# A change to a kernel

A Trainium2 kernel in Tile. Each change is traced through the code before it is run; then its result is given, and at the end why.

## The inputs

From the reference program:

~~~python
D_MODEL = 1024
BATCH = 1
SEQ = 512
DEPTH = 2
CTX_LEN = 256
GRID_W = 64
N_MIXERS = 4
MLP_HIDDEN = 4 * D_MODEL
N_MOD = 6
NORM_EPS = 1e-6
NEG_INF = -1e30
ATTN_HEADS = 16
ATTN_KV_HEADS = 4
ATTN_GROUP = ATTN_HEADS // ATTN_KV_HEADS
HEAD_DIM = D_MODEL // ATTN_HEADS
WINDOW = 128
ATTN_BLOCK = 128
ROPE_BASE = 10000.0
ROPE_AXIS_DIM = HEAD_DIM // 2
ROPE_FREQS = ROPE_AXIS_DIM // 2
GLA_HEADS = 4
GLA_KEY_DIM = D_MODEL // 2
GLA_VAL_DIM = D_MODEL
GLA_DK = GLA_KEY_DIM // GLA_HEADS
GLA_DV = GLA_VAL_DIM // GLA_HEADS
GLA_GATE_RANK = 16
GLA_TAU = 16.0
SCAN_CHUNK = 64
RWKV_HEAD_SIZE = 64
RWKV_HEADS = D_MODEL // RWKV_HEAD_SIZE
RWKV_DECAY_RANK = 64
RWKV_AAA_RANK = 64
RWKV_GATE_RANK = 128
RWKV_LN_EPS = 64e-5
L2_EPS = 1e-12
HGRN_EXPAND = 128
HGRN_HEADS = D_MODEL // HGRN_EXPAND
HGRN_FORGET_DIM = HGRN_HEADS * HGRN_EXPAND
HGRN_IN_DIM = D_MODEL // HGRN_HEADS
N_ATTN_LAYERS = (DEPTH + 3) // N_MIXERS
N_GLA_LAYERS = (DEPTH + 2) // N_MIXERS
DEPTH_2 = 1
CHUNK = 64
def setup_inputs(seed=0):
    out = dict(first_inputs(seed))
    for name, value in second_inputs(seed + 1).items():
        if name != "x":
            out[name + "_2"] = value
    return out
def setup_inputs(seed=0):
    import zlib
    import numpy as np
    out = dict(_drawn_inputs(seed))
    spreads = {}
    factors = {'g_post_mix': 3.098,
     'g_pre_mlp': 3.933,
     'g_post_mlp': 3.417,
     'attn_sink': 8.0,
     'gla_g_norm': 5.267,
     'mix_norm_gain_2': 5.508,
     'b_gate_2': 8.0,
     'q_gain_2': 8.0,
     'k_gain_2': 8.0,
     'rel_bias_2': 7.785,
     'ssm_lambda_re_2': 188.592,
     'ssm_lambda_im_2': 10.226,
     'ssm_log_step_2': 3.302,
     'ssm_b_re_2': 23.326,
     'ssm_b_im_2': 21.641,
     'ssm_c_re_2': 23.464,
     'ssm_c_im_2': 23.508,
     'b_glu_2': 36.629,
     'group_bias_2': 64.0,
     'expert_bias_2': 64.0,
     'ffn_norm_gain_2': 8.0}
    for name, (base, spread) in spreads.items():
        noise = np.random.default_rng([zlib.crc32(name.encode()), seed]).standard_normal(out[name].shape)
        drawn = base * np.exp(spread * noise) if base else spread * noise
        out[name] = jnp.asarray(drawn.astype(out[name].dtype))
    for name, factor in factors.items():
        out[name] = (out[name] * factor).astype(out[name].dtype)
    return out
~~~

## The kernel

This version passes the check below. Parts that the changes do not touch are left out, as marked.

~~~python
import math
from contextlib import ExitStack
import numpy as np
import concourse.bass as bass
import concourse.tile as tile
from concourse import mybir
from concourse.masks import make_identity
F32 = mybir.dt.float32
F32R = mybir.dt.float32r
BF = mybir.dt.bfloat16
I32 = mybir.dt.int32
U32 = mybir.dt.uint32
AF = mybir.ActivationFunctionType
ALU = mybir.AluOpType
AX = mybir.AxisListType
SP = mybir.EngineType.SP
P = 128
D = 1024
KC = 8
L = 512
NCTX = 256
NEG = -1e30
EPS = 1e-6
def _unit_in(w, c=256):
    k, n = w.shape
    return np.ascontiguousarray(
        w.reshape(k // P, P, n // c, c).transpose(2, 1, 0, 3).reshape(n // c, P, -1))
def _unit_out(w):
    k, n = w.shape
    return np.ascontiguousarray(
        w.reshape(k // 256, 2, P, n).transpose(0, 2, 1, 3).reshape(k // 256, P, -1))
def _cols(v):
    return np.ascontiguousarray(v.reshape(-1, P).T)
# ... lines 34 to 47 left out
    def __init__(self):
        self.parts, self.at, self.n = [], {}, 0
    def add(self, name, a):
        a = np.ascontiguousarray(a, np.float32).reshape(P, -1)
        self.at[name] = (self.n, a.shape[1])
        self.parts.append(a)
        self.n += a.shape[1]
    def array(self):
        return np.concatenate(self.parts, axis=1)
# ... lines 57 to 125 left out
class Kern:
    def __init__(self, tc, A, at):
        self.tc, self.nc, self.A, self.at = tc, tc.nc, A, at
        self.stack = ExitStack()
        e = self.stack.enter_context
        self.c = e(tc.tile_pool(name="const", bufs=1))
        self.w = e(tc.tile_pool(name="wstream", bufs=2))
        self.s = None
        self.t = e(tc.tile_pool(name="tiny", bufs=6))
        self.dram = e(tc.tile_pool(name="dram", bufs=1, space=bass.MemoryType.DRAM))
        self.p2 = e(tc.tile_pool(name="ps2", bufs=2, space=bass.MemoryType.PSUM))
        self.p1 = e(tc.tile_pool(name="ps1", bufs=4, space=bass.MemoryType.PSUM))
        nc = self.nc
        self.small = self.c.tile([P, A["small"].shape[1]], F32, name="small")
        nc.sync.dma_start(self.small, A["small"])
        self.ident = self.c.tile([P, P], F32, name="ident")
        make_identity(nc, self.ident)
        self.identb = self.c.tile([P, P], BF, name="identb")
# ... lines 144 to 146 left out
        self.mhalf = self.c.tile([P, 4], F32, name="mhalf")
        nc.vector.memset(self.mhalf, -0.5)
    def right(self, name, bufs=1):
        return self.tc.tile_pool(name=name, bufs=bufs, side=self.sides["right"])
    def left(self, name, bufs=1):
        return self.tc.tile_pool(name=name, bufs=bufs, side=self.sides["left"])
    def opened(self, pool):
        st = ExitStack()
        return st.enter_context(pool), st
    def scratch(self, side="right"):
        st = ExitStack()
        self.s = st.enter_context(self.tc.tile_pool(name="scratch", bufs=1, side=side))
        return st
    def residual(self, ctx):
        lat = self.stack.enter_context(self.left("xl"))
        return [(lat if i < 4 else ctx).tile([P, D], F32, name=self.nm("x")) for i in range(6)]
    def sm(self, name):
        a, n = self.at[name]
        return self.small[:, a:a + n]
    def nm(self, s):
        self.n += 1
        return f"{s}_{self.n}"
    def raw(self, ap, tag="raw"):
        r = self.w.tile([P, 2048], F32, tag=tag, name=self.nm("raw"))
        self.nc.sync.dma_start(r, ap)
        return r
    def unit(self, ap, r=None):
        r = self.raw(ap) if r is None else r
        hi = self.w.tile([P, 2048], F32R, tag="whi", name=self.nm("whi"))
        lo = self.w.tile([P, 2048], F32R, tag="wlo", name=self.nm("wlo"))
        self.nc.scalar.copy(hi, r)
        self.nc.vector.tensor_sub(lo, r, hi.bitcast(F32))
        return hi, lo
    def bank(self):
        return self.p1.tile([P, 512], F32, tag="b", name=self.nm("b"))
    def bank2(self):
        return self.p2.tile([P, 1024], F32, tag="b2", name=self.nm("b2"))
    def tiny(self, n, dt=F32):
        return self.t.tile([P, n], dt, tag=f"t{n}", name=self.nm("t"))
    def mm3(self, out, ah, al, bh, bl, start, stop):
        mm = self.nc.tensor.matmul
        mm(out, ah, bh, start=start, stop=False)
        mm(out, ah, bl, start=False, stop=False)
        mm(out, al, bh, start=False, stop=stop)
    def mm3s(self, outs, ah, al, bhs, bls, start, stop):
        mm = self.nc.tensor.matmul
        for o, b in zip(outs, bhs):
            mm(o, ah, b, start=start, stop=False)
        for o, b in zip(outs, bls):
            mm(o, ah, b, start=False, stop=False)
        for o, b in zip(outs, bhs):
            mm(o, al, b, start=False, stop=stop)
# ... lines 199 to 207 left out
        for _ in range(3):
# ... lines 209 to 212 left out
    def sumsq(self, x, n=D):
        ss = self.tiny(1)
        junk = self.s.tile([P, D], BF, tag="junk", name=self.nm("junk"))
        self.nc.scalar.activation(junk[:, :n], x, AF.Square, accum_out=ss)
        return ss
    def prenorm(self, x, scale, shift, h, col, wide=True):
# ... lines 219 to 221 left out
        xn = self.s.tile([P, D], F32, tag="xn", name=self.nm("xn"))
        nc.vector.tensor_scalar(xn, x, r, None, op0=ALU.mult)
        f = self.s.tile([P, KC, P], F32, tag="h", name=self.nm("h"))
# ... lines 225 to 239 left out
    def postnorm(self, x, y, gate):
        nc = self.nc
        ss2 = self.tiny(2)
        for n, b in enumerate(y):
            junk = self.s.tile([P, D], BF, tag="junk", name=self.nm("junk"))
# ... lines 245 to 248 left out
        for n, b in enumerate(y):
            d = slice(n * 512, n * 512 + 512)
            t = self.s.tile([P, 512], F32, tag="pn", name=self.nm("pn"), bufs=2)
            nc.vector.scalar_tensor_tensor(t, b, r, gate[:, d], op0=ALU.mult, op1=ALU.mult)
            nc.vector.tensor_add(x[:, d], x[:, d], t)
    def mod_init(self):
        nc = self.nc
        self.csil = self.c.tile([P, KC, 32], F32, name="csil")
        nc.vector.memset(self.csil, 0.0)
        nc.scalar.activation(self.csil[:, :, 0:2], self.sm("c").rearrange("p (k b) -> p k b", b=2), AF.Silu)
        self.modT = [self.c.tile([P, 48, 2], F32, name=f"modT{l}") for l in range(2)]
        self.aff = {}
    def mod_half(self, pool, l, m, half, tag="rows", raws=("raw", "raw"), own=None):
        nc = self.nc
        b = self.bank()
        for u in range(2):
            w = self.A[f"w_mod{l}"][4 * m + 2 * half + u]
            if own:
                r = own.tile([P, 2048], F32, tag="mraw", name=self.nm("raw"), bufs=4)
# ... lines 268 to 276 left out
        rows = pool.tile([P, 4, P], F32, tag=tag, name=self.nm("rows"), bufs=1)
# ... lines 278 to 287 left out
    def mod_affine(self, l, which, ks=slice(0, KC)):
        nc = self.nc
        m0 = 0 if which == "mix" else 3
        if (l, which) not in self.aff:
            self.aff[l, which] = [self.c.tile([P, 2, KC], F32, name=self.nm("aff")) for _ in range(2)]
        sc, sh = self.aff[l, which]
        gp = self.sm(f"g_pre_{which}{l}")
        at = lambda m: slice(8 * m + ks.start, 8 * m + ks.stop)
# ... lines 296 to 300 left out
    def mod_gate(self, l, which, b, pool):
        nc = self.nc
        m = 2 if which == "mix" else 5
        v = self.tiny(KC)
        nc.vector.tensor_mul(v, self.modT[l][:, 8 * m:8 * m + 8, b], self.sm(f"g_post_{which}{l}"))
        out = pool.tile([P, D], F32, tag=f"gate{b}", name=self.nm("gate"))
        ps = self.bank2()
        for k in range(KC):
            nc.tensor.matmul(ps[:, k * P:k * P + P], v[:, k:k + 1].to_broadcast([P, P]), self.ident,
                             start=True, stop=True)
        nc.scalar.copy(out, ps)
        return out
    def inproj(self, hs, unit, m, outs, kcs=KC):
        wh, wl = unit
        n = wh.shape[1] // kcs
        for kc in range(kcs):
            c = slice(kc * n + m * P, kc * n + m * P + P)
            self.mm3s(outs, wh[:, c], wl[:, c], [h[0][:, kc, :] for h in hs], [h[1][:, kc, :] for h in hs],
                      kc == 0, kc == kcs - 1)
    def natproj(self, h, t, unit, out, kcs=KC):
        wh, wl = unit
        n = wh.shape[1] // kcs
        d = slice(t * P, t * P + P)
        for kc in range(kcs):
            c = slice(kc * n, kc * n + n)
            self.mm3(out, h[0][:, kc, d], h[1][:, kc, d], wh[:, c], wl[:, c], kc == 0, kc == kcs - 1)
    def pair(self, pool, tag, shape):
        return tuple(pool.tile(shape, F32R, tag=tag + x, name=self.nm(tag)) for x in "hl")
def first_norm(K, h):
    nc, A = K.nc, K.A
    hi, lo = h
    K.mod_init()
    with K.left("start") as sp, K.scratch():
        xT = sp.tile([P, KC, NCTX + L], F32, name="xT")
        xs = []
        for i in range(6):
            xs.append(sp.tile([P, D], F32, tag="xi", name=K.nm("x"), bufs=6))
            nc.sync.dma_start(xs[i], A["ctx"][i] if i < 2 else A["x"][i - 2])
        def turned(i, x):
            r = K.rsqrt(K.sumsq(x), 1, D)
            nc.vector.tensor_scalar(x, x, r, None, op0=ALU.mult)
            b = K.bank2().rearrange("p (k t) -> p k t", k=KC)
            for kc in range(KC):
                nc.tensor.transpose(b[:, kc, :], x[:, kc * P:(kc + 1) * P], K.ident)
            nc.scalar.copy(xT[:, :, i * P:i * P + P], b)
        def affine(kc):
            f = xT[:, kc, :]
            nc.vector.tensor_scalar(f[:, :NCTX], f[:, :NCTX], sc[:, 1, kc:kc + 1], sh[:, 1, kc:kc + 1],
                                    op0=ALU.mult, op1=ALU.add)
            nc.scalar.activation(f[:, NCTX:], f[:, NCTX:], AF.Identity, scale=sc[:, 0, kc:kc + 1],
                                 bias=sh[:, 0, kc:kc + 1])
            nc.scalar.copy(hi[:, kc, :], f)
            nc.vector.tensor_sub(lo[:, kc, :], f, hi[:, kc, :].bitcast(F32))
# ... lines 354 to 366 left out
def layer0_attn(K):
    tc, nc, A = K.tc, K.nc, K.A
    st = ExitStack()
    rp = st.enter_context(K.right("rope"))
    rope = rp.tile([P, 2, L], F32, name="rope")
# ... lines 372 to 377 left out
    with ExitStack() as left:
        qp = left.enter_context(tc.tile_pool(name="qkv", bufs=1))
        Q = [qp.tile([P, NCTX + L], F32R, name=K.nm("Q")) for _ in range(16)]
        KH = [qp.tile([P, NCTX + L], F32R, name=K.nm("KH")) for _ in range(4)]
        KL = [qp.tile([P, NCTX + L], F32R, name=K.nm("KL")) for _ in range(4)]
        V = qp.tile([P, 6, 256], F32, name="v")
        mask = qp.tile([P, 2, P], BF, name="mask")
# ... lines 385 to 389 left out
        sk = qp.tile([P, 3, 16], BF, name="sk")
        sr = qp.tile([P, 16], F32, name="sr")
        sink3 = qp.tile([3, 16], BF, name="sink3")
        one3 = qp.tile([3, P], BF, name="one3")
# ... lines 394 to 401 left out
        with st:
            swap = [(i + 16) % 32 for i in range(32)]
            def qk_chunk(u, m, isq):
                b = K.bank2()
                K.inproj([hc, hl], u, m, [b[:, 0:NCTX], b[:, 512:1024]])
                s = 0.125 if isq else 1.0
                r = rp.tile([P, NCTX + L], F32, tag="r", name=K.nm("r"), bufs=2)
                t = rp.tile([P, L], F32, tag="rt", name=K.nm("rt"), bufs=2)
                nc.scalar.activation(r[:, :NCTX], b[:, :NCTX], AF.Copy, scale=s)
                nc.vector.stream_shuffle(t, b[:, 512:], swap)
                nc.vector.tensor_mul(t, t, rope[:, 1, :])
                nc.vector.scalar_tensor_tensor(r[:, NCTX:], b[:, 512:], s, rope[:, 0, :], op0=ALU.mult, op1=ALU.mult)
                nc.vector.scalar_tensor_tensor(r[:, NCTX:], t, s, r[:, NCTX:], op0=ALU.mult, op1=ALU.add)
                return r
# ... lines 416 to 437 left out
        K.ctx_pool, K.ctx_close = K.opened(K.right("xc"))
        K.opool = ExitStack()
        op = K.opool.enter_context(K.right("oT"))
        oc = op.tile([P, KC, NCTX], F32, name="oTc")
        ol = op.tile([P, KC, L], F32, name="oTl")
        mods = [(0, m, x) for m in (2, 3, 4, 5) for x in range(2)]
        mods += [(1, m, x) for m in (1, 0) for x in range(2)]
        with K.right("att", 2) as ap:
            def scores(qb, j):
# ... lines 447 to 455 left out
                if lat and j % 2 == 0:
                    three = K.w.tile([P, 2048], F32, tag="wlo", name=K.nm("p3"))[:, :1926]
                    three = three.rearrange("p (g n) -> p g n", g=3)
                for g in range(4):
                    h = 4 * j + g
                    S = K.bank2()
# ... lines 462 to 475 left out
                    elif lat or g % 2 == 0:
                        p = ap.tile([P, 642], F32, tag="p", name=K.nm("p"), bufs=10)
# ... lines 478 to 483 left out
                    yield
                done.append((qb, j, pr, den, [2 + w for w in range(w0, w1 + 1)] + [0, 1]))
            def values(*two):
                qb, j, _, _, tiles = two[0]
                nt = len(tiles)
                for _, _, _, den, _ in two:
                    nc.vector.reciprocal(den, den)
                O = K.bank()
                for c, kt in enumerate(tiles):
                    if c % 2 == 0:
                        n_t[0] += n_t[0] > 0
                        if n_t[0] % 3:
                            w = K.w.tile([P, 2048], F32, tag="whi", name=K.nm("pt"))
                        else:
                            w = ap.tile([P, 2048], F32, tag="pt", name=K.nm("pt"), bufs=1)
                    ts = []
                    for i, (_, _, pr, _, _) in enumerate(two):
                        T = K.bank()
                        for g in range(4):
                            nc.tensor.transpose(T[:, g * P:g * P + P], pr[g][:, c * P:c * P + P], K.ident)
                        x = (c % 2 * 2 + i) * 512
                        ts.append(w[:, x:x + 512])
                        if i:
                            nc.vector.tensor_copy(ts[i], T)
# ... lines 508 to 518 left out
                R = K.bank()
# ... lines 520 to 548 left out
def out_full(K, w_units, tiles, finish, side="right", pre=(), cut=KC - 1, loaded=None):
    nc = K.nc
    with K.tc.tile_pool(name="wres", bufs=1, side=K.sides[side]) as wp:
        def split(i, o, t):
            oh = wp.tile([P, KC, P], F32R, tag="oh", name=K.nm("oh"), bufs=2)
            ol = wp.tile([P, KC, P], F32R, tag="ol", name=K.nm("ol"), bufs=2)
            for kcs, x in o if isinstance(o, list) else [(slice(0, KC), o)]:
                nc.scalar.copy(oh[:, kcs], x[:, :, t * P:t * P + P])
                nc.vector.tensor_sub(ol[:, kcs], x[:, :, t * P:t * P + P], oh[:, kcs].bitcast(F32))
            return oh, ol
        us = [pre[u] if pre else K.unit(w_units[u]) for u in range(2)]
        now = split(*tiles[0])
        for u in range(2, 4):
            r = K.raw(w_units[u])
            hi, lo = (wp.tile([P, 2048], F32R, name=K.nm("wr")) for _ in range(2))
            nc.scalar.copy(hi, r)
            nc.vector.tensor_sub(lo, r, hi.bitcast(F32))
            us.append((hi, lo))
        us = [[x.rearrange("p (a b) -> p a b", a=2) for x in u] for u in us]
        if loaded:
            loaded()
        last = None
        for x, (i, _, _) in enumerate(tiles):
            oh, ol = now
            bs = [K.bank(), K.bank()]
            for kc in range(KC):
                wh, wl = us[kc // 2]
                n = [slice(0, 512), slice(512, 1024)]
                K.mm3s(bs, oh[:, kc, :], ol[:, kc, :], [wh[:, kc % 2, x] for x in n],
                       [wl[:, kc % 2, x] for x in n], kc == 0, kc == KC - 1)
                if kc == 0 and x + 1 < len(tiles):
                    now = split(*tiles[x + 1])
                if last and kc == cut:
# ... lines 582 to 584 left out
def mlp(K, l, hs, nts, finish, swap, side, split=False, filler=None):
    tc, nc, A = K.tc, K.nc, K.A
    NB = 16
    ntile = sum(nts)
    where = [(g, t) for g, n in enumerate(nts) for t in range(n)]
    with tc.tile_pool(name="mlp", bufs=1, side=side) as mp, tc.tile_pool(name="mlph", bufs=4, side=side) as hp:
        acc = [mp.tile([P, D], F32, name=K.nm("acc")) for _ in range(ntile)]
        hid = {}
        def first(b):
            u = K.unit(A[f"w_mlp_in{l}"][b])
            hid[b] = []
            for m in range(2):
# ... lines 597 to 604 left out
                for g, c, n, out in parts:
                    hh, hl = (x[:, c:c + n] for x in pairs[g])
                    f = hp.tile([P, nts[g] * P], F32, tag=f"hf{g}", name=K.nm("hf"), bufs=1)[:, :n]
# ... lines 608 to 610 left out
                    nc.vector.tensor_sub(hl, f, hh.bitcast(F32))
                hid[b].append(pairs)
        def second(blocks):
            us = [K.unit(A[f"w_mlp_out{l}"][b]) for b in blocks]
            ks = [(b, m) for b in blocks for m in range(2)]
            for i, (g, t) in enumerate(where):
                d = slice(t * P, t * P + P)
                bs = [K.bank(), K.bank()]
                for x, (b, m) in enumerate(ks):
# ... lines 620 to 622 left out
                    K.mm3s(bs, hh[:, d], hl[:, d], [wh[:, x] for x in n], [wl[:, x] for x in n],
                           x == 0, x == len(ks) - 1)
                for n in range(2):
                    a = acc[i][:, n * 512:n * 512 + 512]
                    if blocks[0] == 0:
                        nc.scalar.copy(a, bs[n])
                    else:
                        nc.vector.tensor_add(a, a, bs[n])
                if blocks[-1] == NB - 1 and i:
                    finish(i - 1, [acc[i - 1][:, :512], acc[i - 1][:, 512:]])
            if blocks[-1] == NB - 1:
                finish(i, [acc[i][:, :512], acc[i][:, 512:]])
        for b in range(NB):
            first(b)
            if 0 < b < NB - 1:
                second([b - 1])
            if filler and b == 1:
                z = hp.tile([P, nts[0] * P], F32, tag="hf0", name=K.nm("hf"), bufs=1)
# ... lines 641 to 644 left out
        swap()
        second([NB - 2, NB - 1])
def layer0(K):
    A = K.A
    oc, ol, w_o = layer0_attn(K)
    X = K.residual(K.ctx_pool)
# ... lines 651 to 655 left out
    pre = lambda i, sc, sh, wide=True: K.prenorm(X[i], sc[:, i // 4], sh[:, i // 4], h[i // 4], i % 4 * P, wide)
    with K.scratch(), K.right("gate") as gp:
        gates = []
        def finish(i, bs):
            if not gates:
                gates.extend(K.mod_gate(0, "mix", b, gp) for b in range(2))
            K.postnorm(X[i], bs, gates[i // 4])
            if i < 4:
                pre(i, sc, sh)
        def loads():
            for i, x in enumerate(X):
                K.nc.sync.dma_start(x, A["x"][i] if i < 4 else A["ctx"][i - 4])
        out_full(K, A["w_o0"], [(i, ol, i) for i in range(4)] + [(4 + i, oc, i) for i in range(2)], finish,
                 pre=w_o, loaded=loads)
    K.opool.close()
    h[1] = K.pair(h_close.enter_context(K.left("h1c")), "hc", [P, KC, NCTX])
    with K.scratch(), K.right("gate") as gp:
        for i in (4, 5):
            pre(i, sc, sh, False)
        gates2 = []
        def swap():
            gates2.extend(K.mod_gate(0, "mlp", b, gp) for b in range(2))
            h_close.close()
            hp, K.h_close = K.opened(K.left("h2l"))
            hcp, K.hc_close = K.opened(K.left("h2c"))
            h[:] = [K.pair(hp, "hl", [P, KC, L]), K.pair(hcp, "hc", [P, KC, NCTX])]
        def finish2(i, y):
            K.postnorm(X[i], y, gates2[i // 4])
            pre(i, sc1, sh1)
        mlp(K, 0, list(h), [4, 2], finish2, swap, "right")
    K.ctx_close.close()
    return X[:4], h
def layer1_mix(K, hl, hc):
    tc, nc, A = K.tc, K.nc, K.A
    v, a, mm = nc.vector, nc.scalar, nc.tensor.matmul
    s = 1.0 / 16.0
    K.opool = ExitStack()
    qk = K.opool.enter_context(K.right("glaqk"))
    zq = qk.tile([P, 4, L], F32, name="zq")
    zk = qk.tile([P, 4, NCTX + L], F32, name="zk")
    st = ExitStack()
    zp = st.enter_context(K.right("gla"))
    zv = zp.tile([P, 6, D], F32, name="zv")
    zd = zp.tile([P, NCTX + L], F32R, name="zd")
    wu = zp.tile([P, 2, 512], F32R, name="wu")
    def v_unit(c):
        u = K.unit(A["gla_in"][4 + c])
        d = slice(c * 256, c * 256 + 256)
        for t in (2, 3, 4, 5, 0, 1):
            b = K.bank()
            K.natproj(hc if t < 2 else hl, t if t < 2 else t - 2, u, b[:, :256])
            a.copy(zv[:, t, d], b[:, :256])
    with K.right("glaw") as wp:
        v_unit(0)
        v_unit(1)
        wf = wp.tile([P, 2, 512], F32, name="wu_f")
        wh = wp.tile([P, 2, 512], F32R, name="wu_h")
        nc.scalar.dma_start(wf, A["gla_up"])
        less = wp.tile([P, 1], F32, name="less")
# ... lines 715 to 723 left out
        wd = [wp.tile([P, KC, 96], t, name=K.nm("wd")) for t in (F32, F32R, F32R)]
# ... lines 725 to 750 left out
    K.hc_close.close()
    pp = st.enter_context(K.right("glap", 2))
    og = pp.tile([P, 4, D], F32, name="og", bufs=1)
    gn = pp.tile([P, 256], F32, name="gla_gn", bufs=1)
    nc.scalar.dma_start(gn, A["gla_gn"][None, :].to_broadcast([P, 256]))
    ones = pp.tile([P, NCTX], F32, name="ones", bufs=1)
    v.memset(ones, 1.0)
    reset = pp.tile([P, L], F32, name="reset", bufs=1)
# ... lines 759 to 761 left out
    def gate_unit(c, u):
        d = slice(c * 256, c * 256 + 256)
        for t in range(4):
            b = K.bank()
            K.natproj(hl, t, u, b[:, :256])
            v.tensor_copy(og[:, t, d], b[:, :256])
    def decays(h):
        out = []
        for d in range(2):
# ... lines 771 to 775 left out
            e = pp.tile([P, NCTX + L], F32, tag="e", name=K.nm("e"), bufs=1)
            g = e
            cu = pp.tile([P, NCTX + L], F32, tag="cu", name=K.nm("cu"), bufs=1)
# ... lines 779 to 784 left out
            m3 = pp.tile([P, 3, 4], F32, tag=f"m3{d}", name=K.nm("m3"), bufs=4)
# ... lines 786 to 798 left out
            q = pp.tile([P, L], F32, tag=f"q{d}", name=K.nm("qd"), bufs=4 - 3 * d)
            k = pp.tile([P, NCTX + L], F32, tag=f"k{d}", name=K.nm("ki"), bufs=4 - 3 * d)
# ... lines 801 to 806 left out
            v.tensor_mul(ko, k, zk[:, h, :])
            out.append((qo, ko, m3))
        return out
    def states(h, dec):
# ... lines 811 to 815 left out
        kc_ = hp.tile([P, 4, P], F32, tag="ktc", name=K.nm("ktc"), bufs=1)
        a.copy(kc_, chunks(b))
        kt = []
        for d in range(2):
            lo, e_lm = (0, 2) if d == 0 else (1, 0)
            ke = hp.tile([P, 3, P], F32, tag=f"ke{d}", name=K.nm("ke"), bufs=1)
# ... lines 822 to 826 left out
            x = hp.tile([P, 3, P], F32, tag=f"kt{d}", name=K.nm("ktl"), bufs=1)
            a.copy(x, chunks(b)[:, :3])
            kt.append((lo, x))
        AT = hp.tile([P, 4, P], F32, tag="AT", name=K.nm("AT"))
        Af, Ab = K.bank(), K.bank()
# ... lines 832 to 843 left out
        S = hp.tile([P, 2, 256], F32, tag="S0", name=K.nm("S"))
        a.copy(S, b.rearrange("p (d x) -> p d x", d=2))
        S = [S[:, 0], S[:, 1]]
        ST = [[None] * 4, [None] * 4]
        for n in range(4):
            if n < 3:
                b = K.bank()
            for d in range(2):
                c = n if d == 0 else 3 - n
                ST[d][c] = S[d]
                if n < 3:
                    mm(half(b, d), kt[d][1][:, c - kt[d][0]], zv[:, 2 + c, vs], start=True, stop=True)
                    S2 = hp.tile([P, 256], F32, tag=f"S{d}{n}", name=K.nm("S"))
# ... lines 857 to 859 left out
        for d in range(2):
            x = chunks(dec[d][0])
            v.tensor_mul(x, x, dec[d][2][:, 2 * d, :, None].to_broadcast([P, 4, P]))
            qs.append(x)
        return AT, ST, qs
    def output(h, AT, ST, qs):
        O = K.bank2()
        ss = K.tiny(4)
        vs = slice(h * 256, h * 256 + 256)
        for c in range(4):
# ... lines 870 to 873 left out
            junk = hp.tile([P, 256], BF, tag="jk", name=K.nm("jk"))
# ... lines 875 to 877 left out
        for c in range(4):
            y = hp.tile([P, 256], F32, tag="y", name=K.nm("y"), bufs=4)
            v.scalar_tensor_tensor(y, O[:, c * 256:c * 256 + 256], r[:, c:c + 1], og[:, c, vs],
                                   op0=ALU.mult, op1=ALU.mult)
            ys.append(y)
        return h, ys
    def turn(h, ys):
        for t, dst in ((0, zq[:, h, :]), (1, zk[:, h, NCTX:])):
            b = K.bank()
            for c in range(4):
                nc.tensor.transpose(b[:, c * P:c * P + P], ys[c][:, t * P:t * P + P], K.ident)
            a.copy(dst, b)
# ... lines 890 to 906 left out
    K.h_close.close()
    hp = st.enter_context(K.right("glah", 2))
    dbl = hp.tile([P, P], F32, name="dbl", bufs=1)
    v.tensor_scalar(dbl, K.ident, 1.0, None, op0=ALU.add)
    upper = hp.tile([P, P], F32, name="upper", bufs=1)
# ... lines 912 to 914 left out
    upi = hp.tile([P, P], I32, name="upi", bufs=1)
    v.tensor_copy(upi, upper)
    S, Y = {}, {}
    for h in range(6):
# ... lines 919 to 927 left out
        for i in range((2, 2, 1, 1, 1, 1)[h]):
            K.mod_half(hp, *mods.pop(0), tag="ktc", raws=(("whi", "wlo"), ("raw", "raw"))[i])
        if 1 <= h < 5:
            Y[h - 1] = output(h - 1, *S[h - 1])
# ... lines 932 to 937 left out
def layer1(K, X, h, ssm):
# ... lines 939 to 941 left out
    h3 = K.pair(hp, "hl", [P, KC, L])
    with K.scratch(), K.right("gate") as gp:
        gates = []
        def finish(i, bs):
            if not gates:
                gates.append(K.mod_gate(1, "mix", 0, gp))
            K.postnorm(X[i], bs, gates[0])
            K.prenorm(X[i], sc[:, 0], sh[:, 0], h3, i * P)
        out_full(K, K.A["w_o1"], [(i, oT, i) for i in range(4)], finish)
    K.opool.close()
    h = []
    with K.scratch(), K.right("gate") as gp:
        gates2 = []
        def swap():
            gates2.append(K.mod_gate(1, "mlp", 0, gp))
            t_close.close()
            h_close.close()
            hp, K.h_close = K.opened(K.left("h4"))
            h.extend(K.pair(hp, "hl", [P, KC, L]))
        def finish2(i, y):
            K.postnorm(X[i], y, gates2[0])
            K.prenorm(X[i], K.sm("mix_gain"), None, h, i * P)
        tp, t_close = K.opened(K.left("ssmt"))
        mlp(K, 1, [h3], [4], finish2, swap, "right", True, ssm.constants(tp))
    return h
class SSM:
    def __init__(self, K):
        self.K = K
        self.w1 = K.dram.tile([P, 2, 16, P], F32, name="ssm_w1")
        self.g = K.dram.tile([P, 2, 16, P], F32, name="ssm_g")
        self.k = K.dram.tile([16, 32, 15, 16], F32, name="ssm_k")
        self.a8 = K.c.tile([P, 2, 2, 16], F32, name="ssm_a8")
    def constants(self, tp):
        K = self.K
        nc, v, a = K.nc, K.nc.vector, K.nc.scalar
        tn = lambda *s: tp.tile([P] + list(s), F32, name=K.nm("st"), bufs=1)
# ... lines 978 to 982 left out
        B = tp.tile([P, 2, 16, 16], F32, name="ssm_b", bufs=1)
        C = tp.tile([P, 2, 16, 16], F32, name="ssm_c", bufs=1)
# ... lines 985 to 987 left out
        ki = tp.tile([P, 16], I32, name="ssm_ki", bufs=1)
        PR, PI = tn(9, 16), tn(9, 16)
# ... lines 990 to 997 left out
        def wrap(z):
            for cmp, s in ((ALU.is_gt, 1.0), (ALU.is_lt, -1.0)):
                v.tensor_scalar(t, z, s * math.pi, -s * 2 * math.pi, op0=cmp, op1=ALU.mult)
                add(z, z, t)
            v.tensor_scalar(z, z, 3.1415925, -3.1415925, op0=ALU.min, op1=ALU.max)
# ... lines 1003 to 1050 left out
        QR, QI = tn(8, 16), tn(8, 16)
# ... lines 1052 to 1058 left out
        W = w[:, :, 0:8]
        for part in range(2):
            F = tp.tile([P, 16, 8, 16], F32, tag="ssm_F", name=K.nm("F"), bufs=1)
# ... lines 1062 to 1066 left out
            for q in range(4):
# ... lines 1068 to 1070 left out
                f = tp.tile([P, 4, P], F32, tag="ssm_w", name=K.nm("w1"), bufs=2)
# ... lines 1072 to 1075 left out
        G = tn(2, 16, 9, 16)
# ... lines 1077 to 1090 left out
        bd = tp.tile([P, 2, 16, 32], F32, tag="ssm_F", name="ssm_bd", bufs=1)
# ... lines 1092 to 1102 left out
        kk = tp.tile([P, 4, P], F32, tag="ssm_w", name="ssm_kk", bufs=2)
        a.copy(kk, b.rearrange("p (q x) -> p q x", q=4))
        same = tn(16)
# ... lines 1106 to 1116 left out
    def inputs(self, zp, sp, u_rows):
        K = self.K
        nc, v, a = K.nc, K.nc.vector, K.nc.scalar
        ur = u_rows.rearrange("(j t) f -> j t f", t=8)
        UT = self.UT = zp.tile([P, 32, 64], F32, name="ssm_ut")
        Z = self.Z = zp.tile([P, 65, 2, 16], F32, name="ssm_z")
        v.memset(Z[:, 0], 0.0)
        for q in range(4):
            U = sp.tile([64, 8, P], F32, tag="ssm_u", name=K.nm("U"), bufs=1)
            nc.gpsimd.dma_start(U, ur[:, :, q * P:q * P + P])
            Ug = sp.tile([64, 8, 8, 16], F32, tag="ssm_ug", name=K.nm("Ug"), bufs=1)
# ... lines 1128 to 1132 left out
        for q in range(2):
            for part in range(2):
                w = sp.tile([P, 8, P], F32, tag="ssm_w1", name=K.nm("w1"), bufs=2)
# ... lines 1136 to 1142 left out
    def states(self, zp):
        v, Z = self.K.nc.vector, self.Z
        for j in range(1, 63):
            w = zp.tile([P, 2, 2, 16], F32, tag="ssm_t", name=self.K.nm("t"), bufs=2)
            v.tensor_mul(w, Z[:, j, :, None, :].to_broadcast([P, 2, 2, 16]), self.a8)
            v.tensor_add(Z[:, j + 1], Z[:, j + 1], w[:, 0])
            v.tensor_add(Z[:, j + 1], Z[:, j + 1], w[:, 1])
    def load(self, sp):
        nc = self.K.nc
        self.G = sp.tile([P, 2, 16, 2, P], F32, name="ssm_g2", bufs=1)
        self.W3 = sp.tile([P, 32, P], F32, name="ssm_w3", bufs=1)
        for part in range(2):
            for g in range(2):
                s = slice(64 * g, 64 * g + 64)
                nc.gpsimd.memset(self.G[s, part, :, 1 - g], 0.0)
                nc.sync.dma_start(self.G[s, part, :, g], self.g[s, part])
        for t in range(8):
            nc.sync.dma_start(self.W3[16 * t:16 * t + 16].rearrange("p g (t c) -> p g t c", t=8),
                              self.k[:, :, 7 - t:15 - t, :])
    def outputs(self, sp, Q, zT):
        K, Z, UT, G, W3 = self.K, self.Z, self.UT, self.G, self.W3
# ... lines 1164 to 1175 left out
        Y = sp.tile([P, 8, P], F32, tag="ssm_y", name=K.nm("Y"))
# ... lines 1177 to 1183 left out
def block2_mix(K, X, hl, ssm, out):
    tc, nc, A = K.tc, K.nc, K.A
    v = nc.vector
    u_d = K.dram.tile([512, 512], F32, name="u_rows")
    W = A["w_in2"]
    g_d = K.dram.tile([16, P, L], F32, name="gates_d")
    lo_, hi_ = slice(0, 64), slice(64, 128)
    with ExitStack() as left:
        yp = left.enter_context(K.left("b2y"))
        ya = K.pair(yp, "ya", [P, 4, L])
        zT = yp.tile([P, 4, L], F32, name="zT")
        sz, sz_close = K.opened(K.left("b2s"))
        zp, z_close = K.opened(K.left("b2"))
        qT = zp.tile([P, 4, L], F32, name="qT2")
        kT = zp.tile([P, 4, L], F32, name="kT2")
        V = zp.tile([P, 4, 512], F32, name="v2")
        with K.right("b2t", 2) as pp, K.right("b2i") as ip:
            qg = pp.tile([P, 64], F32, name="qg", bufs=1)
            v.tensor_scalar(qg, K.sm("q_gain"), 0.125, None, op0=ALU.mult)
            def u_unit(c):
                w = K.unit(W[c])
                for t in range(4):
                    b = K.bank()
                    K.natproj(hl, t, w, b[:, :256])
                    u = pp.tile([P, 256], F32, tag="u", name=K.nm("u"))
                    nc.scalar.copy(u, b[:, :256])
                    nc.gpsimd.dma_start(u_d[t * P:t * P + P, (c - 6) * 256:(c - 5) * 256], u)
            def qk_unit(c):
                w = K.unit(W[c])
                raw = pp.tile([P, 4, 4, 64], F32, tag="qr", name=K.nm("qr"))
                ss = K.tiny(16)
                for t in range(4):
# ... lines 1216 to 1219 left out
                    sq = pp.tile([P, 4, 64], F32, tag="sq", name=K.nm("sq"))
# ... lines 1221 to 1223 left out
            def qk_norm(c, raw, ss):
                r = K.rsqrt(ss, 16, 64)
                r3 = raw.rearrange("p t h d -> p (t h) d")
                v.tensor_mul(r3, r3, r[:, :, None].to_broadcast([P, 16, 64]))
                gn = qg if c < 2 else K.sm("k_gain")
                v.tensor_mul(r3, r3, gn[:, None, :].to_broadcast([P, 16, 64]))
                b = K.bank2().rearrange("p (m t) -> p m t", m=2)
                for m in range(2):
                    for t in range(4):
                        nc.tensor.transpose(b[:, m, t * P:t * P + P],
                                            raw[:, t, 2 * m:2 * m + 2].rearrange("p h d -> p (h d)"), K.ident)
                nc.scalar.copy((qT if c < 2 else kT)[:, 2 * (c % 2):2 * (c % 2) + 2, :], b)
            def v_unit(c):
                w = K.unit(W[c])
                d = slice((c - 4) * 256, (c - 3) * 256)
                for t in range(4):
                    b = K.bank()
                    K.natproj(hl, t, w, b[:, :256])
                    nc.scalar.copy(V[:, t, d], b[:, :256])
# ... lines 1243 to 1258 left out
        def gate_unit(c):
            w = K.unit(W[8 + c])
            for m in range(2):
                b = K.bank()
                K.inproj([hl], w, m, [b])
                gt = gpool.tile([P, L], F32, tag="g", name=K.nm("g"))
                nc.scalar.copy(gt, b)
                nc.gpsimd.dma_start(g_d[2 * c + m], gt)
                yield
        with K.right("at2", 2) as ap:
            def scores(h):
                TB = ap.tile([P, 512], F32, tag="tb", name=K.nm("tb"))
                nc.sync.dma_start(TB, A["rel"][h])
                nc.gpsimd.memset(TB[0:64, 448:512], NEG)
                s, o = (lo_, hi_) if h % 2 == 0 else (hi_, lo_)
                Q, KH, KL = (ap.tile([P, L], F32R, tag=x, name=K.nm(x), bufs=1) for x in ("Q2", "KH2", "KL2"))
# ... lines 1275 to 1282 left out
                for qt in range(4):
# ... lines 1284 to 1286 left out
                    S = Sb[:, qt % 2 * 512:qt % 2 * 512 + 512]
# ... lines 1288 to 1290 left out
                    sc = ap.tile([P, L], F32, tag="s", name=K.nm("s"))
# ... lines 1292 to 1295 left out
                    p = ap.tile([P, n], F32, tag=f"p{qt}", name=K.nm("p"), bufs=3)
                    nc.scalar.activation(p, sc[:, :n], AF.Exp, bias=nm, accum_out=den[:, qt:qt + 1])
                    pr.append(p)
                    yield
                done.append((h, pr, den))
            def values(*two):
                for h, pr, den in two:
# ... lines 1303 to 1305 left out
                O = K.bank()
                for kt in range(4):
                    d = slice(kt * P, 512)
                    pt = ap.tile([P, 2, 512], F32, tag="pt", name=K.nm("pt"))
                    for i, (h, pr, _) in enumerate(two):
                        T = K.bank()
# ... lines 1312 to 1325 left out
            def gates(c0, c1):
                for c in range(c0, c1):
                    yield from gate_unit(c)
# ... lines 1329 to 1346 left out
        K.opool = ExitStack()
        op = K.opool.enter_context(K.right("mT"))
        mT = op.tile([P, KC, L], F32, name="mT")
        gs = left.enter_context(K.right("gload", 4))
        def branch(w, y, m, f, row):
            b = K.bank()
            K.inproj([y], w, m, [b], kcs=4)
            g = gs.tile([P, L], F32, tag="g", name=K.nm("g"))
            nc.sync.dma_start(g, g_d[row])
            nc.scalar.activation(g, g, AF.Sigmoid, bias=bg[:, row:row + 1])
            return b, g
# ... lines 1358 to 1366 left out
        sz_close.close()
        ys = K.pair(left.enter_context(K.left("b2o")), "ys", [P, 4, L])
        with K.left("ssmz", 2) as sp:
            z = K.pair(sp, "z", [P, 4, L])
# ... lines 1371 to 1373 left out
            for f in range(4):
                b = K.bank()
                K.inproj([z], wg, f, [b], kcs=4)
                g = sp.tile([P, L], F32, tag="gl", name=K.nm("gl"))
# ... lines 1378 to 1389 left out
    def fin(i, bs):
        for n in range(2):
            d = slice(n * 512, n * 512 + 512)
            v.tensor_add(X[i][:, d], X[i][:, d], bs[n])
        if i == 0:
            for n in range(moe.NA):
                moe.fetch(n // 3, n % 3)
        moe.row(X[i], i)
# ... lines 1398 to 1400 left out
class Moe:
    CAP = 128
    EXTRA, MOST = 3, 7
    def __init__(self, K, out):
        self.K, self.out = K, out
        nc, v, gp = K.nc, K.nc.vector, K.nc.gpsimd
        CAP, MOST = self.CAP, self.MOST
        self.st = ExitStack()
        self.mp = self.st.enter_context(K.left("moe"))
        self.wp = self.st.enter_context(K.left("moew"))
        self.xp = self.st.enter_context(K.left("moex", 2))
        self.h_d = K.dram.tile([L, D], F32, name="h_rows")
        self.more = None
        one = self.one
        self.slots = one("slots", [P, P], BF)
        gp.iota(self.slots, pattern=[[1, P]], base=0, channel_multiplier=0, allow_small_or_imprecise_dtypes=True)
# ... lines 1417 to 1427 left out
        self.before = one("before", [P, P], BF)
        gp.memset(self.before, 1.0)
        gp.affine_select(self.before, self.before, pattern=[[1, P]], compare_op=ALU.is_gt, fill=0.0, base=0,
                         channel_multiplier=-1)
# ... lines 1432 to 1441 left out
        self.raws = {}
        self.n = self.nhi = 0
    NA, NB = 5, 5
    def one(self, name, shape, dt=F32):
        return self.mp.tile(shape, dt, name=name)
    def fetch(self, e, u, src=None, after=None):
        i = self.n % (self.NA + self.NB + 2)
        pool, bufs = (self.wp, self.NA) if i < self.NA else (self.K.w, 2) if i < self.NA + 2 else (self.more, self.NB)
        r = pool.tile([P, 2048], F32, tag="raw", name=self.K.nm("raw"), bufs=bufs)
        if after is not None:
            self.K.nc.vector.tensor_copy(r[:, 0:1], after)
        self.K.nc.sync.dma_start(r, self.K.A["w_e"][e, u] if src is None else src)
        self.raws[e, u] = r
        self.n += 1
    def row(self, x, t):
        K = self.K
        nc, v = K.nc, K.nc.vector
        d = slice(t * P, t * P + P)
        xT = self.xp.tile([P, KC, P], F32R, tag="xl", name=K.nm("xT")).bitcast(F32)
        b = K.bank2().rearrange("p (k t) -> p k t", k=KC)
        for k in range(KC):
            nc.tensor.transpose(b[:, k, :], x[:, k * P:k * P + P], K.ident)
        nc.scalar.copy(xT, b)
        ss = K.tiny(1)
        junk = self.xp.tile([P, D], BF, tag="junk", name=K.nm("junk"), bufs=1)
        nc.scalar.activation(junk, x, AF.Square, accum_out=ss)
        r = K.rsqrt(ss, 1, D)
        b = K.bank()
        for k in range(KC):
            nc.tensor.matmul(b[:, :20], xT[:, k, :], self.wr[:, k, :], start=k == 0, stop=k == KC - 1)
        v.scalar_tensor_tensor(self.lg[:, t, :], b[:, :20], r, K.sm("r_bias"), op0=ALU.mult, op1=ALU.add)
        h = self.xp.tile([P, KC, P], F32R, tag="xh", name=K.nm("h")).bitcast(F32).rearrange("p k t -> p (k t)")
        v.scalar_tensor_tensor(h, x, r, self.gain, op0=ALU.mult, op1=ALU.mult)
        nc.gpsimd.dma_start(self.h_d[d, :], h)
        nc.gpsimd.dma_start(self.out[d, :], x)
        self.last_h = h
    def route(self):
        K, one = self.K, self.one
        nc, v, a = K.nc, K.nc.vector, K.nc.scalar
        CAP, MOST = self.CAP, self.MOST
# ... lines 1482 to 1484 left out
        def softmax_num(x, e):
            v.tensor_reduce(m4, x, axis=AX.X, op=ALU.max)
            v.tensor_sub(e, x, bc(m4))
            a.activation(e, e, AF.Exp)
        def first_max(x, oh):
            v.tensor_reduce(m4, x, axis=AX.X, op=ALU.max)
            v.tensor_tensor(oh, x, bc(m4), op=ALU.is_equal)
            v.tensor_mul(oh, oh, self.pref[:, None, :].to_broadcast([P, 4, 4]))
            v.tensor_reduce(s4, oh, axis=AX.X, op=ALU.max)
            v.tensor_tensor(oh, oh, bc(s4), op=ALU.is_equal)
# ... lines 1495 to 1512 left out
        E = E4.rearrange("p x t e -> p (x t) e")
# ... lines 1514 to 1532 left out
        def placed(name, at, which, n, values):
# ... lines 1534 to 1537 left out
            for i, (parts, out, add) in enumerate(values):
                m = one(f"{name}{i}", [P, len(parts), 8, n], BF)
                for j, q in enumerate(parts):
                    v.tensor_mul(m[:, j], which, q[:, :, None].to_broadcast([P, 8, n]))
                d = o[:, i * n:i * n + n]
                for k in range(8):
                    for j in range(len(parts)):
                        nc.tensor.matmul(d, oh[:, k, :], m[:, j, k, :], start=k + j == 0, stop=k + j == 6 + len(parts))
                v.tensor_scalar(out, d, add, None, op0=ALU.add)
                yield
        N = 16 + MOST
        self.tab, self.wts = one("tab", [P, N], I32), one("wts", [P, N])
        w3 = one("w3", [P, 3, 8], BF)
        ids = [self.ids[:, j] for j in range(2)], self.tab, float(L)
        ws = [w3[:, j] for j in range(3)], self.wts, 0.0
        main = placed("oh", rank, E, 16, [(p, o[:, :16], a) for p, o, a in (ids, ws)])
# ... lines 1554 to 1599 left out
        yield from placed("ohx", q, which, MOST, [(p, o[:, 16:], a) for p, o, a in (ids, ws)])
    def gather(self, s, xe):
        at = bass.IndirectOffsetOnAxis(ap=self.tab[:, s:s + 1], axis=0)
        self.K.nc.gpsimd.indirect_dma_start(out=xe, out_offset=None, in_=self.h_d, in_offset=at, bounds_check=L - 1,
                                            oob_is_err=False)
        return xe, at
    def rows_in(self, pool, xe):
        K = self.K
        nc = K.nc
        x = K.pair(self.xp, "x", [P, KC, P])
        b = K.bank2().rearrange("p (k t) -> p k t", k=KC)
        for k in range(KC):
            nc.tensor.transpose(b[:, k, :], xe[:, k * P:k * P + P], K.ident)
        nc.scalar.copy(x[0], b)
        nc.vector.tensor_sub(x[1], b, x[0].bitcast(F32))
        return x
    def split(self, r):
        K = self.K
        pool = self.more if self.nhi % 3 == 2 else K.w
        self.nhi += 1
        hi, lo = (pool.tile([P, 2048], F32R, tag=t, name=K.nm(t)) for t in ("whi", "wlo"))
        K.nc.scalar.copy(hi, r)
        K.nc.vector.tensor_sub(lo, r, hi.bitcast(F32))
        return hi, lo
    def hidden(self, pool, x, unit, w, between=None):
        K = self.K
        b = K.bank()
        for k in range(KC):
            if k % 4 == 0:
                wh, wl = unit(k // 4)
            if k == 4 and between:
                between()
            c = slice((k % 4) * 512, (k % 4) * 512 + 512)
            K.mm3(b, x[0][:, k, :], x[1][:, k, :], wh[:, c], wl[:, c], k == 0, k == KC - 1)
        g = pool.tile([P, 256], F32, tag="g", name=K.nm("g"))
        K.nc.scalar.activation(g, b[:, :256], AF.Silu)
        K.nc.vector.scalar_tensor_tensor(g, g, w, b[:, 256:], op0=ALU.mult, op1=ALU.mult)
        return g
    def turn(self, pool, g):
        K = self.K
        b = K.bank()
        for k in range(2):
            K.nc.tensor.transpose(b[:, k * P:k * P + P], g[:, k * P:k * P + P], K.ident)
        gg = K.pair(pool, "g", [P, 2, P])
        bv = b[:, :256].rearrange("p (k t) -> p k t", k=2)
        K.nc.scalar.copy(gg[0], bv)
        K.nc.vector.tensor_sub(gg[1], bv, gg[0].bitcast(F32))
        return gg
    def down(self, g, unit, y, at):
        K = self.K
        b = K.bank2()
        bs = [b[:, :512], b[:, 512:]]
        wh, wl = unit(2)
        for k in range(2):
            n = [slice(k * D, k * D + 512), slice(k * D + 512, k * D + D)]
            K.mm3s(bs, g[0][:, k, :], g[1][:, k, :], [wh[:, x] for x in n], [wl[:, x] for x in n], k == 0, k == 1)
        K.nc.scalar.copy(y, b)
        K.nc.gpsimd.indirect_dma_start(out=self.out, out_offset=at, in_=y, in_offset=None, compute_op=ALU.add,
                                       bounds_check=L - 1, oob_is_err=False)
    def finish(self, X):
        K = self.K
        nc, tc, A = K.nc, K.tc, K.A
        EXTRA, MOST = self.EXTRA, self.MOST
        N = 16 + EXTRA
        mo = ExitStack()
        self.more = mo.enter_context(K.right("moer"))
        pool = mo.enter_context(K.right("moep", 2))
        XE = X[:2] + [self.xp.tile([P, KC, P], F32R, tag="xl", name=K.nm("xe")).bitcast(F32).rearrange("p k t -> p (k t)")]
        Y = X[2:]
        A3 = len(XE)
        r = self.route()
        n0, n1, n2 = self.NA + 2, self.NA + 5, self.NA + self.NB + 2
        for i in range(self.NA, n1):
            self.fetch(i // 3, i % 3, after=self.last_h[:, 0:1] if i >= n0 else None)
        next(r)
        for x in XE:
            nc.gpsimd.memset(x, 0.0)
        tab = {s: self.gather(s, XE[s]) for s in range(A3)}
        for _ in r:
            pass
        regs = {}
        for i in range(self.n, 3 * N):
            e, u = i // 3, i % 3
            src = None
            if e >= 16:
                if e not in regs:
                    regs[e] = nc.values_load(self.xe_i[0:1, e - 16:e - 15], engines=(SP,), min_val=0, max_val=15)
                src = A["w_e"][bass.ds(regs[e], 1), u].rearrange("o p x -> (o p) x")
            self.fetch(e, u, src, XE[0][:, 0:1] if i < n2 else None)
        unit = lambda e: lambda u: self.split(self.raws[e, u])
        x = {0: self.rows_in(pool, tab[0][0])}
        g = {}
        for e in range(N + 1):
            if e < N:
                if e + A3 < N:
                    tab[e + A3] = self.gather(e + A3, XE[e % A3])
                def rows():
                    x[e + 1] = self.rows_in(pool, tab[e + 1][0])
                g[e] = self.hidden(pool, x[e], unit(e), self.wts[:, e:e + 1], rows if e + 1 < N else None)
            if e:
                self.down(g[e - 1], unit(e - 1), Y[e % 2], tab[e - 1][1])
# ... lines 1701 to 1703 left out
        with tc.If(n_x > EXTRA):
            for s in range(EXTRA, MOST):
                e = nc.values_load(self.xe_i[0:1, s:s + 1], engines=(SP,), min_val=0, max_val=15)
                src = A["w_e"][bass.ds(e, 1)]
                unit = lambda u: K.unit(src[:, u].rearrange("o p x -> (o p) x"))
                t = self.gather(16 + s, XE[0])
                w = self.wts[:, 16 + s:17 + s]
                g = self.turn(pool, self.hidden(pool, self.rows_in(pool, t[0]), unit, w))
                self.down(g, unit, Y[0], t[1])
        mo.close()
        self.st.close()
def program(tc, A, at, out):
    K = Kern(tc, A, at)
    X, h = layer0(K)
    ssm = SSM(K)
    h = layer1(K, X, h, ssm)
    K.sides = {"left": "right", "right": "left"}
    block2_mix(K, X, h, ssm, out).finish(X)
    K.stack.close()
def kernel(**inputs):
    import concourse.bacc as _bacc
    from concourse.bass_utils import run_bass_kernel_spmd as _run
    laid, at = prep(inputs)
    nc = _bacc.Bacc("TRN2", target_bir_lowering=False, num_devices=1)
    arrays, A = {}, {}
    for name, a in laid.items():
        a = np.ascontiguousarray(a)
        arrays[f"in_{name}_dram"] = a
        A[name] = nc.dram_tensor(f"in_{name}_dram", a.shape, mybir.dt.from_np(a.dtype), kind="ExternalInput").ap()
    out = nc.dram_tensor("out_0_dram", (L, D), F32, kind="ExternalOutput").ap()
# ... lines 1734 to 1738 left out
~~~

## The check

Each version is built for the chip and then run in the instruction-level simulator with its race detector on. The run must end, and the outputs must be finite and agree with the reference within bounds. A version can fail by a data race, a semaphore race, a deadlock, NaN or inf, wrong values, a read of memory that it has not written, or a refusal by the build. The simulator fills memory that was never written with NaN and refuses most reads of bytes that still belong to an earlier tile. Tile gives a tile its slot at its first write; tiles of one tag take their slots in the order in which the code first writes them, while other ready work may be reordered; a deadlock over slots is found when the kernel is built.

## Change 1, to the kernel above

~~~diff
--- before.py
+++ after.py
@@ -1439,9 +1439,11 @@
         v.tensor_mul(self.wr, self.wr, K.sm("ffn_gain")[:, :, None].to_broadcast([P, KC, 20]))
         self.gain = one("ffn_gain", [P, D])
         nc.scalar.dma_start(self.gain, K.A["ffn_gain"][None, :].to_broadcast([P, D]))
-        self.raws = {}
+        self.raws, self.sent = {}, []
+        self.behind = mybir.DependencyInfo(mybir.DependencyClass.Sync, mybir.DependencyReason.DATA)
         self.n = self.nhi = 0
-    NA, NB = 5, 5
+    AHEAD = 2
+    NA, NB = 5, 4
     def one(self, name, shape, dt=F32):
         return self.mp.tile(shape, dt, name=name)
     def fetch(self, e, u, src=None, after=None):
@@ -1450,7 +1452,10 @@
         r = pool.tile([P, 2048], F32, tag="raw", name=self.K.nm("raw"), bufs=bufs)
         if after is not None:
             self.K.nc.vector.tensor_copy(r[:, 0:1], after)
-        self.K.nc.sync.dma_start(r, self.K.A["w_e"][e, u] if src is None else src)
+        ins = self.K.nc.sync.dma_start(r, self.K.A["w_e"][e, u] if src is None else src).ins
+        if len(self.sent) >= self.AHEAD:
+            self.K.tc.add_manual_dep(ins, self.sent[-self.AHEAD].name, self.behind, reason="few transfers in flight")
+        self.sent.append(ins)
         self.raws[e, u] = r
         self.n += 1
     def row(self, x, t):
@@ -1664,8 +1669,9 @@
         mo = ExitStack()
         self.more = mo.enter_context(K.right("moer"))
         pool = mo.enter_context(K.right("moep", 2))
-        XE = X[:2] + [self.xp.tile([P, KC, P], F32R, tag="xl", name=K.nm("xe")).bitcast(F32).rearrange("p k t -> p (k t)")]
-        Y = X[2:]
+        rp = mo.enter_context(K.right("moey"))
+        B = X[:4] + [rp.tile([P, D], F32, name=K.nm("xy")) for _ in range(1)]
+        XE, Y = B[:3], B[3:]
         A3 = len(XE)
         r = self.route()
         n0, n1, n2 = self.NA + 2, self.NA + 5, self.NA + self.NB + 2
@@ -1697,7 +1703,7 @@
                     x[e + 1] = self.rows_in(pool, tab[e + 1][0])
                 g[e] = self.hidden(pool, x[e], unit(e), self.wts[:, e:e + 1], rows if e + 1 < N else None)
             if e:
-                self.down(g[e - 1], unit(e - 1), Y[e % 2], tab[e - 1][1])
+                self.down(g[e - 1], unit(e - 1), Y[e % len(Y)], tab[e - 1][1])
             if e < N:
                 g[e] = self.turn(pool, g[e])
         n_x = nc.values_load(self.xe_i[0:1, MOST:MOST + 1], min_val=0, max_val=MOST)
~~~

### Trace

1. The diff, in order.
   - `__init__` of `Moe`: adds the list `self.sent` and the object `self.behind` (class Sync, reason DATA).
   - Class constants: `AHEAD = 2` is new, and `NB` goes from 5 to 4.
   - `fetch`: keeps the DMA instruction through `.ins`. From the third fetch it adds a manual edge to the instruction two fetches back. It touches tag `raw` in pools `wp`, `K.w` and `more`.
   - `finish`: opens pool `moey` with one [128, 1024] F32 tile. `B` is `X[:4]` plus that tile, with `XE = B[:3]` and `Y = B[3:]`. The third gather buffer leaves tag `xl` of `xp`.
   - `down` call: `Y[e % 2]` becomes `Y[e % len(Y)]`.

2. Ring arithmetic. `i = self.n % (self.NA + self.NB + 2)` now has period 11. Residues 0..4 go to `self.wp` with 5 bufs, 5 and 6 to `K.w` with 2, and 7..10 to `self.more` with 4. Four residues for four bufs agrees. `self.more` is None until `finish`, so is it used early? `fin` calls `moe.fetch` for n = 0..4 only, all residues of `wp`. In `finish` the pool is opened before fetches 5..9, so no None is reached.

3. Guards on the first writes. `n0, n1, n2` are 7, 10 and 11. Fetches 5 and 6 take no `after`; 7, 8 and 9 copy from `self.last_h[:, 0:1]`; the later loop starts at `self.n` = 10, and only i = 10 is below `n2`, copying from `XE[0][:, 0:1]`. `last_h` was written in full by `v.scalar_tensor_tensor(h, ...)` in `row`. `XE[0]` was written by `nc.gpsimd.memset(x, 0.0)` and then the gather. Both sources are F32, as is `r`, and the DMA then overwrites the column in the same tile, so Tile sees that write-after-write. No unwritten read arises here.

4. Direction of the manual edge. At the third fetch `len(self.sent)` is 2 and `self.sent[-2]` is fetch 0; at fetch 10 it is fetch 8; at the last, fetch 56, it is fetch 54. The call passes the newer instruction first and the older one's name second. Does the newer wait for the older? The documented form is `add_manual_dep(from_inst, to_inst.name, ...)`, and the companion `issue_after(ins)` describes an edge to `ins` from each later instruction, queueing them behind it. By that reading "from" waits on "to", so fetch 2 waits on fetch 0. The opposite reading would clash with program order. The class Sync fits a DMA: two DMAs issued by one engine are not ordered in completion, as the Trainium skill's DMA page says, so an issue-order edge would not limit the number in flight. Nothing relies on the edge for data: every fetch writes its own tile.

5. Can the edge combined with slots close a cycle? Even and odd fetches form two chains, so fetch i also waits on i-2, i-4 and so on. The fetches of 10..56 are written in code before any split, so reuse depends on the scheduler releasing slots as the splits run. Consumption order is units 0 and 1 of expert e, then unit 2 of e-1: raws 0, 1, 3, 4, 2, 6, 7, 5, 9, 10, 8, 12, 13, 11, and on.
   - First reuse: fetch 11 (`wp`) needs raw 0 split. That needs fetch 0 and nothing later.
   - Fetch 13 needs a third free `wp` slot: raw 3 is third in the order, with 4 and 2 next. All lie below 11 and are loaded without reuse.
   - Fetches 16 and 17 (`K.w`) need 6, then 5. Raw 5 comes after 6 and 7, both loaded.
   - Fetches 18..21 (`more`) need 7, 9, 10 and 8.
   - Middle: expert 9 reads raws 27 and 28 and then 26. Fetches 27 and 28 are residues 5 and 6, after 16 and 17, consumed at experts 5 and 6.
   - Last: fetch 56 is residue 1 in `wp`, and needs its ring predecessors from 44..48, which are consumed by expert 16.
   In each case the needed split lies about three experts before its fetch is wanted, and every split needs only older fetches. The edges point from newer to older, so no cycle closes.

6. The tail fetches with runtime addresses, i = 48..56, take `regs[e]` on SP. `values_load` reads `self.xe_i`, which the route writes; `for _ in r: pass` has been traced before. The route's inner lines are left out, but it does not visibly use `fetch` or a raw tile, so the chain does not feed back into it.

7. Splits. `nhi % 3` is unchanged, and `more` still holds one `whi` and one `wlo`. `K.w` keeps two of each. The order in which these tags are written is as before.

8. Space. `more` drops one 8 KiB raw slot (2048 × 4 bytes), while `moey` adds 4 KiB (1024 × 4). The net is 4 KiB less per partition. Tag `xl` keeps its bufs since `row` still uses it. `moey` is opened last in `mo` and closed first, before `mo.close()` ends `moer`, so the stack side is respected.

9. Gather buffers. `layer0` returns `X[:4]`, each [128, 1024] F32, and `layer1` and `block2_mix` pass that list on. So `XE` is X[0], X[1], X[2], and `A3` stays 3. X[2] was read in `row` by transposes, the Square activation, the `h` product and `nc.gpsimd.dma_start(self.out[d, :], x)`. Can the memset of X[2] overtake that store? It is the same tile object, and Tile tracks write-after-read on it. The `for x in XE` loop zeroes all three, so rows skipped by `bounds_check=L - 1` read zeros. `rows_in` slices `xe[:, k * P:k * P + P]` of an F32 tile against `K.ident`, also F32: legal for a transpose.

10. Gather reuse. At e = 0, `tab[3]` gathers into XE[0]; `x[0]` was built from XE[0] before that, so this is a tracked write after read. At e = 1 the gather fills XE[1], whose reader `rows()` ran during e = 0. At e = 15 slot 18 goes to XE[0], read at 15 by the earlier hidden step. The last gather is at e + 3 = 18, and N = 19.

11. Output buffers. `Y` is X[3] and the new tile; `len(Y)` is 2, so indices match the old ones. At e = 1, Y[1] is the new tile, and `K.nc.scalar.copy(y, b)` writes all 1024 columns before the scatter reads it. At e = 2, Y[0] is X[3], whose store to `self.out` from `row` is tracked. At e = 19, Y[1] again. In the `tc.If` body `Y[0]` and `XE[0]` still exist.

12. Accumulation into `self.out`. Accumulating DMAs beside other accesses of the same bytes lose additions, by the Trainium skill's DMA rules. The scatters still all name `self.out`, two Y tiles still alternate, and Tile orders accesses to that tensor. The diff removes no wait here.

13. Weighing. No step reached a fault. The riskiest new piece is the Sync edge between weight loads under an 11-slot ring; the step-5 runs close it, with edges going only to older fetches. The remaining doubt is how the builder treats `.ins` and a Sync-class manual edge. The riskiest new data access is the zeroing and gather into X[2], closed by `for x in XE:` with tracked reads. The forecast is a pass.

Verdict before the run: it passes the check (chance of passing: 84 in 100).

### Result

The version passed the check.

## Why change 1 passed

A near version deadlocked:

~~~text
DeadlockException: Deadlock detected!
Tile raw_2842_17689 (needed by I-17690, InstDMACopy from kernel.py::1453) is waiting for a slot of tag 'raw' of pool 'wstream' (bufs=2); all of that tag's slots are held by raw_2830_17665, raw_2831_17667.
Tile whi_2946_18171 (needed by I-18173, InstTensorCopy from kernel.py::1621) is waiting for a slot of tag 'whi' of pool 'moer' (bufs=1); all of that tag's slots are held by whi_2931_18091.
Tile x_2921_18032 (needed by I-18043, InstTensorTensor from kernel.py::1614) is waiting for a slot of tag 'xl' of pool 'moex' (bufs=2); all of that tag's slots are held by xy_2811_17406, xy_2812_17407.
[cut]
~~~

From that version to this one:

~~~diff
--- before.py
+++ after.py
@@ -1440,7 +1440,9 @@
         self.gain = one("ffn_gain", [P, D])
         nc.scalar.dma_start(self.gain, K.A["ffn_gain"][None, :].to_broadcast([P, D]))
-        self.raws = {}
+        self.raws, self.sent = {}, []
+        self.behind = mybir.DependencyInfo(mybir.DependencyClass.Sync, mybir.DependencyReason.DATA)
         self.n = self.nhi = 0
-    NA, NB = 5, 5
+    AHEAD = 2
+    NA, NB = 5, 4
     def one(self, name, shape, dt=F32):
         return self.mp.tile(shape, dt, name=name)
@@ -1451,5 +1453,8 @@
         if after is not None:
             self.K.nc.vector.tensor_copy(r[:, 0:1], after)
-        self.K.nc.sync.dma_start(r, self.K.A["w_e"][e, u] if src is None else src)
+        ins = self.K.nc.sync.dma_start(r, self.K.A["w_e"][e, u] if src is None else src).ins
+        if len(self.sent) >= self.AHEAD:
+            self.K.tc.add_manual_dep(ins, self.sent[-self.AHEAD].name, self.behind, reason="few transfers in flight")
+        self.sent.append(ins)
         self.raws[e, u] = r
         self.n += 1
@@ -1665,6 +1670,6 @@
         self.more = mo.enter_context(K.right("moer"))
         pool = mo.enter_context(K.right("moep", 2))
-        B = X[:4] + [self.xp.tile([P, KC, P], F32R, tag=t, name=K.nm("xy")).bitcast(F32).rearrange("p k t -> p (k t)")
-                     for t in ("xl", "xl", "xh", "xh")]
+        rp = mo.enter_context(K.right("moey"))
+        B = X[:4] + [rp.tile([P, D], F32, name=K.nm("xy")) for _ in range(1)]
         XE, Y = B[:3], B[3:]
         A3 = len(XE)
~~~

The place most easily broken is slot sharing in `self.xp`. `rows_in` calls `K.pair(self.xp, "x", [P, KC, P])`, and `pair` appends "h" and "l", so each row block takes a slot of tags `xh` and `xl`, two slots each. A long-lived buffer under those tags takes slots away from `rows_in`.

The new buffer instead comes from `rp.tile([P, D], F32, name=K.nm("xy"))` in `moey`, so nothing long-lived holds `xl` or `xh` during the expert loop. The starting kernel held one `xl` slot for its third `XE` tile and left one free.

The near version put four tiles under `("xl", "xl", "xh", "xh")`, as `Y[1]` to `Y[4]`. By its indices, `Y[1]` is first written at trip 1 and last at trip 16, and `Y[2]` at trips 2 and 17. Both `xl` slots then stay held, and the `rows_in` of trip 3 has none.

The message says so: `x_2921_18032` waits for `xl`, held by `xy_2811_17406` and `xy_2812_17407`. The waits on `whi` in `moer` and `raw` in `wstream` likely back up behind it. The deciding rule, a tile keeps its slot until its last use, comes from the message and the code.

On a chip. No chip run of this version is shown, and a pass in the simulator leaves that open.

The trace in hindsight. The forecast was right, but its decisive fact was missed. Step 8 touched it with "Tag `xl` keeps its bufs since `row` still uses it"; it omits that `rows_in` writes `xl` and `xh` too, which is where the near version stuck. Step 13 ranked the Sync edge and the gather into X[2] riskiest instead.

Step 10 is false in "read at 15 by the earlier hidden step": the block for slot 15 is built from XE[0] in trip 14, by `rows()`.

Step 9 is too broad in "rows skipped by `bounds_check=L - 1` read zeros": the memset runs once, before the first gather into each buffer, so after a later gather a skipped row still holds finite data of an earlier slot. It also errs in saying that `layer1` and `block2_mix` pass the list on: `program` hands the same `X` to both and to `finish`.

Step 5's recount holds: ring of 11, 57 fetches. Step 4's edge direction was inferred from the API form; the pass shows that the edge builds and closes no cycle. `.ins` is settled. Step 6 rested on left-out `route` lines.

To carry over. When long-lived buffers move between pools, list every user of each tag they take, including tags built by string joining as in `pair`, and check that a slot remains free for the tiles needed before those buffers' last use.
